# A change to a kernel

A Trainium2 kernel in Tile for eight cores. Each change is traced through the code before it is run; then its result is given, and at the end why.

## The inputs

From the reference program:

~~~python
D_MODEL = 1024
BATCH = 1
SEQ = 512
DEPTH = 2
D_FF = ((8 * D_MODEL // 3 + 127) // 128) * 128
FFN_HALF = 0.5
N_SUB = 3
ML_HEADS = 4
ML_QK = D_MODEL // 2
ML_V = D_MODEL
ML_DK = ML_QK // ML_HEADS
ML_DV = ML_V // ML_HEADS
ML_CHUNK = 64
ML_IN = 2 * ML_QK + 2 * ML_V + 2 * ML_HEADS
MB_EXPAND = 2
MB_DI = MB_EXPAND * D_MODEL
MB_HEADDIM = 64
MB_HEADS = MB_DI // MB_HEADDIM
MB_GROUPS = 4
MB_HPG = MB_HEADS // MB_GROUPS
MB_STATE = 128
MB_CONV = 4
MB_CHUNK = 128
MB_CONV_DIM = MB_DI + 2 * MB_GROUPS * MB_STATE
MB_IN = 2 * MB_DI + 2 * MB_GROUPS * MB_STATE + MB_HEADS
N_MLSTM_LAYERS = (DEPTH + 1) // 2
N_MAMBA_LAYERS = DEPTH // 2
EPS = 1e-6
kernel_name = "hybrid_mlstm_mamba2_macaron_adaln"
_drawn_inputs = setup_float32
def setup_float32(seed: int = 0) -> dict:
    key = jax.random.key(0)
    ks = jax.random.split(key, 24)
    D = D_MODEL
    nrm = lambda k, shape, fan_in: jax.random.normal(k, shape, jnp.float32) * (fan_in ** -0.5)
    u_dt = jax.random.uniform(ks[17], (N_MAMBA_LAYERS, MB_HEADS), jnp.float32)
    dt0 = jnp.exp(u_dt * (math.log(0.1) - math.log(1e-3)) + math.log(1e-3))
    ig_b = 0.5 * jax.random.normal(ks[12], (N_MLSTM_LAYERS, ML_HEADS), jnp.float32)
    fg_b = 3.0 + 3.0 * jax.random.uniform(ks[13], (N_MLSTM_LAYERS, ML_HEADS), jnp.float32)
    return {
        "x": jax.random.normal(ks[0], (BATCH, SEQ, D), jnp.float32),
        "c": jax.random.normal(ks[1], (BATCH, D), jnp.float32),
        "ada_w": 0.5 * nrm(ks[2], (DEPTH, D, 3 * N_SUB * D), D),
        "ada_b": 0.02 * jax.random.normal(ks[3], (DEPTH, 3 * N_SUB * D), jnp.float32),
        "norm_pre": 1.0 + 0.1 * jax.random.normal(ks[4], (DEPTH, N_SUB, D), jnp.float32),
        "norm_post": 1.0 + 0.1 * jax.random.normal(ks[5], (DEPTH, N_SUB, D), jnp.float32),
        "ffn_w1": nrm(ks[6], (DEPTH, 2, D, D_FF), D),
        "ffn_w3": nrm(ks[7], (DEPTH, 2, D, D_FF), D),
        "ffn_w2": nrm(ks[8], (DEPTH, 2, D_FF, D), D_FF),
        "ml_w_in": nrm(ks[9], (N_MLSTM_LAYERS, D, ML_IN), D),
        "ml_b_gate": jnp.concatenate([ig_b, fg_b], axis=-1),
        "ml_norm_w": 1.0 + 0.1 * jax.random.normal(ks[10], (N_MLSTM_LAYERS, ML_V), jnp.float32),
        "ml_w_out": nrm(ks[11], (N_MLSTM_LAYERS, ML_V, D), ML_V),
        "mb_w_in": nrm(ks[14], (N_MAMBA_LAYERS, D, MB_IN), D),
        "mb_conv_w": nrm(ks[15], (N_MAMBA_LAYERS, MB_CONV, MB_CONV_DIM), MB_CONV),
        "mb_conv_b": 0.02 * jax.random.normal(ks[16], (N_MAMBA_LAYERS, MB_CONV_DIM), jnp.float32),
        "mb_dt_bias": dt0 + jnp.log(-jnp.expm1(-dt0)),
        "mb_A_log": jnp.log(jax.random.uniform(ks[18], (N_MAMBA_LAYERS, MB_HEADS), jnp.float32, 1.0, 16.0)),
        "mb_D": 1.0 + 0.1 * jax.random.normal(ks[19], (N_MAMBA_LAYERS, MB_HEADS), jnp.float32),
        "mb_norm_w": 1.0 + 0.1 * jax.random.normal(ks[20], (N_MAMBA_LAYERS, MB_DI), jnp.float32),
        "mb_w_out": nrm(ks[21], (N_MAMBA_LAYERS, MB_DI, D), MB_DI),
    }
def setup_float32(seed=0):
    import zlib
    import numpy as np
    out = dict(_drawn_inputs(seed))
    spreads = {}
    factors = {'mb_conv_b': 8.0, 'mb_D': 2.941}
    for name, (base, spread) in spreads.items():
        noise = np.random.default_rng([zlib.crc32(name.encode()), seed]).standard_normal(out[name].shape)
        drawn = base * np.exp(spread * noise) if base else spread * noise
        out[name] = __import__('jax').numpy.asarray(drawn.astype(out[name].dtype))
    for name, factor in factors.items():
        out[name] = (out[name] * factor).astype(out[name].dtype)
    return out
def setup_inputs():
    return {k: jnp.asarray(v).astype(jnp.bfloat16) for k, v in setup_float32(0).items()}
~~~

## The kernel

This version passes the check below. Parts that the changes do not touch are left out, as marked.

~~~python
from concourse import bass, mybir
import concourse.tile as tile
BF = mybir.dt.bfloat16
F32 = mybir.dt.float32
I32 = mybir.dt.int32
AF = mybir.ActivationFunctionType
OP = mybir.AluOpType
AX = mybir.AxisListType
ALL = [list(range(8))]
EPS = 1e-6
EPS_HI = 1.0223388671875e-3
EPS_LO = 1024 * EPS - EPS_HI
NH = 2
TOK = 512 // NH
OWN = TOK // 8
NT = TOK // 128
KF = (128, 128, 96)
def input_shard_spec():
    a = ("core_a", "core_b", "hbm")
    return {
# ... lines 21 to 27 left out
        "mb_dt_bias": (None, a),
        "mb_A_log": (None, a),
        "mb_D": (None, a),
# ... lines 31 to 36 stand in the diff
        self.const, self.work, self.psum = const, work, psum
        self.pid = self.nc.sync.partition_id()
    def sb(self, shape, dt, name, **kw):
        return self.const.tile(shape, dt, name=name, **kw)
    def wk(self, shape, dt, name, tag=None, **kw):
        return self.work.tile(shape, dt, name=name, tag=tag or name, **kw)
    def ps(self, shape, dt=F32, name="mm", tag=None, **kw):
        return self.psum.tile(shape, dt, name=name, tag=tag or name, **kw)
    def gate(self, dmas, inst):
        if inst is None:
            return
        for d in dmas:
            self.tc.add_manual_dep(
                d.ins,
                inst.ins.name,
                mybir.DependencyInfo(mybir.DependencyClass.Sync, mybir.DependencyReason.DATA),
                reason="paced load",
            )
# ... lines 55 to 61 left out
    def sigmoid(self, x, tag, bias=None):
        nc = self.nc
        m, n = x.shape[0], x.shape[-1]
        c = self.wk([128, n], F32, tag + "c")[0:m, :]
        v = self.wk([128, n], F32, tag)[0:m, :]
        if bias is None:
            nc.vector.tensor_scalar(c, x, -80.0, None, OP.max)
        else:
            nc.vector.tensor_scalar(c, x, bias, -80.0, OP.add, OP.max)
        nc.scalar.activation(v, c, AF.Exp, scale=-1.0)
        nc.scalar.activation(v, v, AF.Ln, bias=1.0)
        nc.scalar.activation(v, v, AF.Exp, scale=-1.0)
        return c, v
    def consts(self):
        nc = self.nc
        self.ident = self.sb([128, 128], BF, "ident")
        self.identf = self.sb([128, 128], F32, "identf")
        self.trif = self.sb([128, 128], F32, "trif")
        self.trib = self.sb([128, 128], BF, "trib")
        self.negm = self.sb([128, 128], BF, "negm")
        self.onesb = self.sb([128, 128], BF, "onesb")
# ... lines 83 to 101 left out
    def load_x(self):
        nc, pid = self.nc, self.pid
        xs = self.sb([8 * 8, 1024], BF, "xs")
        for h in range(NH):
            nc.sync.dma_start(out=xs[h * OWN:(h + 1) * OWN, :],
                              in_=self.ins["x"][0, bass.ds(pid * OWN + h * TOK, OWN), :])
        pt = self.ps([128, 8, 64], BF, "xT", tag="mm")
        for c in range(8):
            nc.tensor.transpose(pt[:, c, :], xs[:, c * 128:(c + 1) * 128], self.ident[0:64, 0:64])
        self.x = []
        for h in range(NH):
            t = self.sb([128, 8, OWN], F32, f"x{h}")
            nc.vector.tensor_copy(t[:], pt[:, :, h * OWN:(h + 1) * OWN])
            self.x.append(t)
    def rows(self, srcs, name):
        n = sum(k for _, k in srcs)
        st = self.sb([n, 128], BF, name + "_r")
        o = 0
        for ap, k in srcs:
            self.nc.sync.dma_start(out=st[o:o + k, :], in_=ap)
            o += k
        return st, n, name
    def cols(self, rows):
        nc = self.nc
        st, n, name = rows
        pt = self.ps([128, n], BF, name + "_p", tag="mm")
# ... lines 128 to 132 left out
        ins, nc = self.ins, self.nc
# ... lines 134 to 139 left out
        ins = self.ins
# ... lines 141 to 152 left out
    def mods(self, l, s, adaw, out):
# ... lines 154 to 160 left out
        mg = self.sb([128, 8, 24], F32, f"mg{l}{s}")
        with tc.collective(replica_groups=ALL, shared_outs=[mg[:]], sems=1, stream="m") as cc:
            inc = cc.remote_dma_broadcast_einops(mg[:], mp[:], remote_sem=cc.sems[0], repeat="R p f -> S p R f")
            cc.wait_inc(cc.sems[0], inc, acquire=[mg[:]])
# ... lines 165 to 172 left out
        G = self.sb([128, 8], F32, f"G{l}{s}")
# ... lines 174 to 181 left out
    def pre(self, h, mods, sub, mixer, ha):
        nc, tc = self.nc, self.tc
        x = self.x[h]
        sq = self.wk([128, 8, OWN], BF, f"sqx{h}")
# ... lines 186 to 194 left out
        _, m, _ = mods[sub]
# ... lines 196 to 201 left out
        with tc.collective(replica_groups=ALL, shared_outs=[t[:]], sems=1, stream=f"h{h}") as cc:
            inc = cc.remote_dma_broadcast_einops(t[:], hm[:], remote_sem=cc.sems[0], repeat=pat)
            cc.wait_inc(cc.sems[0], inc, acquire=[t[:]])
        ha[h] = t
        yield
    def a2a(self, h, part, width):
        tc = self.tc
        rec = self.wk([128, 8, width], BF, f"rec{h}", tag=f"rec{h}")
        with tc.collective(replica_groups=ALL, shared_outs=[rec[:]], sems=1, stream=f"h{h}") as cc:
            inc = cc.remote_dma_broadcast_einops(rec[:], part[:], remote_sem=cc.sems[0],
                                                 rearrange="R p S f -> S p R f")
            cc.wait_inc(cc.sems[0], inc, acquire=[rec[:]])
        return rec
    def post(self, h, rec, mod, scaled, hook):
        nc = self.nc
        _, _, G = mod
# ... lines 218 to 224 stand in the diff
            rf = rec[:].rearrange("p (g e) f -> p g e f", e=2)
            s8 = self.wk([128, 4, 2 * OWN], F32, f"s8{h}")
# ... lines 227 to 249 stand in the diff
        nc.vector.tensor_tensor(y[:], y[:], r[:].unsqueeze(1).to_broadcast([128, 8, OWN]), OP.mult)
        x = self.x[h]
        nc.vector.tensor_tensor(x[:], x[:], y[:], OP.add)
    def down(self, h, srcs, wts, part, W, split=False):
        nc = self.nc
        pv = part[:, :, 0:8 * OWN].rearrange("p s (c f) -> p c s f", c=8)
        pds = {}
        K = len(srcs)
        def mm(d, e, k):
            c = 2 * d + e
            nc.tensor.matmul(pds[d][:, e, :], lhsT=wts[k][:, c * 128:(c + 1) * 128], rhs=srcs[k],
# ... lines 261 to 285 left out
        nc, ins = self.nc, self.ins
# ... lines 287 to 292 left out
        b += [nc.sync.dma_start(out=t2[:, 0:2, :], in_=w2[0:256, :].rearrange("(c p) f -> p c f", p=128)),
              nc.sync.dma_start(out=t2[0:96, 2, :], in_=w2[256:352, :])]
        return (lambda: (t1, t3, t2)), a, b
# ... lines 296 to 306 stand in the diff
            p = self.ps([128, TOK], F32, "up", tag=tag)
# ... lines 308 to 321 stand in the diff
        out[h] = self.a2a(h, part, 8 * OWN)
        yield
    def load_ml(self):
        nc, ins, pid = self.nc, self.ins, self.pid
        w = ins["ml_w_in"][0].rearrange("(c p) f -> p c f", p=128)
        hd = pid // 2
# ... lines 328 to 331 left out
        wo = self.sb([128, 1024], BF, "ml_wo")
        gt = self.sb([128, 8, 8], BF, "ml_gt")
        bg = self.sb([128, 2], BF, "ml_bg")
        nw = self.sb([128, 1], BF, "ml_nw")
        ds = [
            nc.sync.dma_start(out=q[:], in_=w[:, :, bass.ds(hd * 128, 128)]),
            nc.sync.dma_start(out=k[:], in_=w[:, :, bass.ds(hd * 128 + 512, 128)]),
            nc.sync.dma_start(out=v[:, :, 0:128], in_=w[:, :, bass.ds(pid * 128 + 1024, 128)]),
            nc.sync.dma_start(out=v[:, :, 128:129], in_=w[:, :, bass.ds(hd + 3072, 1)]),
            nc.sync.dma_start(out=v[:, :, 129:130], in_=w[:, :, bass.ds(hd + 3076, 1)]),
            nc.sync.dma_start(out=o[:], in_=w[:, :, bass.ds(pid * 128 + 2048, 128)]),
            nc.sync.dma_start(out=wo[:], in_=ins["ml_w_out"][0]),
            nc.sync.dma_start(out=bg[:, 0:1], in_=ins["ml_b_gate"][0:1, bass.ds(hd, 1)].to_broadcast([128, 1])),
            nc.sync.dma_start(out=bg[:, 1:2], in_=ins["ml_b_gate"][0:1, bass.ds(hd + 4, 1)].to_broadcast([128, 1])),
            nc.sync.dma_start(out=nw[:], in_=ins["ml_norm_w"][0, :].rearrange("(p o) -> p o", o=1)),
        ]
        ws = self.sb([128, 1024], BF, "ml_ws")
        def prep():
# ... lines 350 to 357 stand in the diff
            self.nc.tensor.matmul(p[0:m, :], lhsT=w[:, c, :], rhs=ha[:, c, :, :], start=(c == 0), stop=(c == 7))
        return p
    def toks(self, ha, c, j):
        n = 128 // OWN
        return ha[:, c, n * j:n * (j + 1), :].rearrange("p r f -> p (r f)")
    def mlstm(self, h, ha, wt, out, st):
        nc = self.nc
# ... lines 365 to 391 stand in the diff
        nc.scalar.activation(ab[:], gat[:, 1, :], AF.Abs)
        nc.scalar.activation(ab[:], ab[:], AF.Exp, scale=-1.0)
        nc.scalar.activation(ab[:], ab[:], AF.Ln, bias=1.0)
# ... lines 395 to 400 stand in the diff
            for i, l in enumerate(prev):
                nc.tensor.matmul(pF[:, j:j + 1], lhsT=self.onesf[:], rhs=l, start=(i == 0), stop=False)
            nc.tensor.matmul(pF[:, j:j + 1], lhsT=self.trif[:], rhs=lf[:, j:j + 1], start=(len(prev) == 0), stop=True)
        F = self.wk([128, NT], F32, f"Fcol_{h}")
        nc.vector.tensor_copy(F[:], pF[:])
        u = self.sb([128, NT], F32, f"u{h}")
# ... lines 407 to 478 stand in the diff
        if bias is None:
            nc.vector.tensor_scalar(sv[:], pss[:], scale, 0.5 * EPS, OP.mult, OP.add)
        else:
            nc.vector.scalar_tensor_tensor(sv[:], pss[:], scale, bias[:], OP.mult, OP.add)
        ss = sv[:].rearrange("p (s f) -> p s f", s=8)
        nc.vector.tensor_copy(hi, ss)
        nc.vector.tensor_tensor(part[:, :, 9 * OWN:10 * OWN], ss, hi, OP.subtract)
        yield from self.down(h, gs, wts, part, W)
        out[h] = self.a2a(h, part, W)
        yield
    def load_mb(self):
        nc, ins, pid = self.nc, self.ins, self.pid
        w = ins["mb_w_in"][0].rearrange("(c p) f -> p c f", p=128)
        grp = pid // 2
        ds = []
# ... lines 494 to 497 left out
        B = self.sb([128, 8, 128], BF, "mb_B")
        C = self.sb([128, 8, 128], BF, "mb_C")
        dtw = self.sb([128, 8, 4], BF, "mb_dt")
        wo = self.sb([128, 2, 1024], BF, "mb_wo")
        ld(x[:], w[:, :, bass.ds(pid * 256 + 2048, 256)])
        ld(B[:], w[:, :, bass.ds(grp * 128 + 4096, 128)])
        ld(C[:], w[:, :, bass.ds(grp * 128 + 4608, 128)])
        ld(dtw[:], w[:, :, bass.ds(pid * 4 + 5120, 4)])
        ld(z[:], w[:, :, bass.ds(pid * 256, 256)])
        ld(wo[:], ins["mb_w_out"][0].rearrange("(c p) f -> p c f", p=128))
        ws = self.sb([128, 2, 1024], BF, "mb_ws")
# ... lines 509 to 517 stand in the diff
        ds = []
        def ld(out, in_):
            ds.append(nc.sync.dma_start(out=out, in_=in_))
        rows = self.sb([22, 128], BF, "mb_rows")
        for r, (name, lead) in enumerate((("mb_conv_w", 4), ("mb_conv_b", 1))):
            base = 16 * r
            for k in range(lead):
                src = (lambda st, n: ins[name][0, k, bass.ds(st, n)]) if lead == 4 else (
                    lambda st, n: ins[name][0, bass.ds(st, n)])
                ld(rows[base + 4 * k:base + 4 * k + 2, :], src(pid * 256, 256).rearrange("(c p) -> c p", p=128))
# ... lines 528 to 535 left out
    def prep_mb(self):
        nc = self.nc
        rows, hv = self.mb_rows
        pt = self.ps([128, 22], BF, "mb_rp", tag="sm")
        nc.tensor.transpose(pt[:], rows[:], self.ident[0:22, 0:22])
        cols = self.sb([128, 22], F32, "mb_cols")
        nc.vector.tensor_copy(cols[:], pt[:])
        diag = self.sb([128, 16, 128], BF, "mb_diag")
        for i in range(16):
            nc.vector.tensor_scalar(diag[:, i, :], self.ident[:], cols[:, i:i + 1], None, OP.mult)
        dtb = self.sb([128, 4], F32, "mb_dtb")
        nc.vector.tensor_copy(dtb[:], hv[:, 0, :])
        A = self.sb([128, 4], F32, "mb_A")
        nc.scalar.activation(A[:], hv[:, 1, :], AF.Exp)
        nc.vector.tensor_scalar(A[:], A[:], -1.0, None, OP.mult)
        Dc = self.sb([128, 2], F32, "mb_Dc")
        for j in range(2):
            for e in range(2):
                nc.vector.tensor_copy(Dc[64 * e:64 * e + 64, j:j + 1], hv[64 * e:64 * e + 64, 2, 2 * j + e:2 * j + e + 1])
# ... lines 555 to 565 stand in the diff
        ab = self.wk([128, NT, 4], F32, f"dab{h}")
        nc.scalar.activation(ab[:], dr[:], AF.Abs)
        nc.scalar.activation(ab[:], ab[:], AF.Exp, scale=-1.0)
        nc.scalar.activation(ab[:], ab[:], AF.Ln, bias=1.0)
# ... lines 570 to 576 stand in the diff
        else:
            nc.vector.tensor_copy(pre[:, :, 0:3], st["pre"][:, :, TOK:TOK + 3])
# ... lines 579 to 616 stand in the diff
        nc.vector.tensor_scalar(na[:], a[:, 0:NT, :], -1.0, None, OP.mult)
        hi = self.wk([128, NT, 4], BF, f"ahi{h}")
# ... lines 619 to 635 stand in the diff
                o = pr[:, b, :]
                nc.tensor.matmul(o, lhsT=hi[:, j, hd:hd + 1].to_broadcast([128, 128]), rhs=self.ident[:], start=True, stop=False)
# ... lines 638 to 659 stand in the diff
        for i in range(NT):
            n = NT - i
# ... lines 662 to 678 stand in the diff
            if h < NH - 1:
# ... lines 680 to 696 stand in the diff
                hd = 2 * c + e
                o = py[64 * e:64 * e + 64, :]
                b = 0
                for i in range(NT):
                    n = NT - i
                    nc.tensor.matmul(o[:, i * 128:], lhsT=xdt[:, i, hd * 64:(hd + 1) * 64], rhs=Wm[:, hd, b:b + n, :],
                                     start=(i == 0), stop=(i == NT - 1 and not h))
# ... lines 704 to 720 stand in the diff
                nc.vector.tensor_tensor(xw[:], xdt[:, j, :].rearrange("p (h d) -> p h d", h=4),
                                        wsd[:, j, :].unsqueeze(2).to_broadcast([128, 4, 64]), OP.mult)
                nc.tensor.matmul(pst[:], lhsT=btok[j][:], rhs=xw[:].rearrange("p h d -> p (h d)"), start=(j == 0), stop=(j == NT - 1))
# ... lines 724 to 748 stand in the diff
            tc.tile_pool(name="psum", bufs=1, space=bass.MemoryType.PSUM) as psum:
        PS = {"mm": 4, "acc": 2, "sm": 1, "ch": 1}
# ... lines 751 to 757 stand in the diff
        net.consts()
        net.load_small()
        subs = [(l, s) for l in range(2) for s in range(3)]
        ada, wts, late = {}, {}, {}
        def load(sub, inst):
            ada[sub], a = net.load_ada(*sub)
            if sub[1] == 1:
                wts[sub], b, late[sub] = net.load_ml() if sub[0] == 0 else net.load_mb()
            else:
# ... lines 767 to 774 stand in the diff
        next(first)
        net.gate(net.w1_load, net.mod_out)
        net.load_cols()
        st = {"lf": [], "u": [], "M": [], "k": [], "v": []}
        ha = {}
        pres = [net.pre(h, mods, subs[0], False, ha) for h in range(NH)]
        for p in pres:
            next(p)
        for _ in first:
            pass
        for h in range(NH):
            for _ in pres[h]:
                pass
            if h == 0:
                net.gate(late[0, 0][0:1], net.pre_out)
        def chain(h, rec, l, s, nxt, hook):
            yield from net.post(h, rec, mods[l, s], s == 1, hook)
            if nxt:
                yield from net.pre(h, mods, nxt, nxt[1] == 1, ha)
# ... lines 794 to 807 stand in the diff
            out, gens = {}, {}
# ... lines 809 to 819 stand in the diff
                    if h == 0 and nxt:
                        net.gate(late[nxt], inst)
                    if h == 0 and n == 1:
                        net.gate(net.load_mb_rows(), inst)
                    if h == 1 and n + 2 < len(subs):
# ... lines 825 to 830 stand in the diff
                        pass
                    pend = None
                if t == "A":
                    next(gen(0), None)
                elif t == "B":
                    next(gen(1), None)
                elif t == "p" and pend:
                    next(pend, None)
                elif t == "q":
# ... lines 840 to 853 stand in the diff
                    net.gate(late[0, 0][1:], net.mark)
                elif t == "l":
                    load(nxt, net.mark)
            for h in range(NH):
                for _ in gen(h):
                    pass
            for _ in mine:
                pass
            pend = chain(1, out[1], l, s, nxt, hook(1))
        for _ in pend:
            pass
~~~

## The check

Each version is built for the chip and then run in the instruction-level simulator with its race detector on. The run must end, and the outputs must be finite and agree with the reference within bounds. A version can fail by a data race, a semaphore race, a deadlock, NaN or inf, wrong values, a read of memory that it has not written, or a refusal by the build. The simulator fills memory that was never written with NaN and refuses most reads of bytes that still belong to an earlier tile. Tile gives a tile its slot at its first write; tiles of one tag take their slots in the order in which the code first writes them, while other ready work may be reordered; a deadlock over slots is found when the kernel is built.

## Change 1, to the kernel above

~~~diff
--- before.py
+++ after.py
@@ -31,6 +31,8 @@
         "mb_norm_w": (None, a),
         "mb_w_out": (None, a, None),
     }
+class Weights(tuple):
+    prep = None
 class Net:
     def __init__(self, tc, ins, outs, const, work, psum):
         self.tc, self.nc, self.ins, self.out = tc, tc.nc, ins, outs[0]
@@ -218,7 +220,7 @@
         W = 8 * OWN
         y = self.wk([128, 8, OWN], F32, f"y{h}")
         pt = self.ps([128, W], F32, "ych", tag="ch")
-        py = pt[:]
+        py = pt[:].rearrange("p (c f) -> p c f", c=8)
         if not scaled:
             slots = [rec[:, r, :] for r in range(8)]
         else:
@@ -227,23 +229,23 @@
             nc.vector.tensor_tensor(s8[:], rf[:, :, 0, W:W + 2 * OWN], rf[:, :, 1, W:W + 2 * OWN], OP.add)
             s4 = self.wk([128, 4, OWN], F32, f"s4{h}")
             nc.vector.tensor_tensor(s4[:], s8[:, :, 0:OWN], s8[:, :, OWN:2 * OWN], OP.add)
+            t4 = self.wk([128, 4, W], BF, f"t4{h}")
+            nc.vector.tensor_tensor(t4[:], rf[:, :, 0, 0:W], rf[:, :, 1, 0:W], OP.add)
             l4 = self.wk([128, 4, OWN], F32, f"l4{h}")
             nc.scalar.activation(l4[:], s4[:], AF.Ln)
             rb = self.wk([128, 4, OWN], BF, f"rb{h}")
             nc.scalar.activation(rb[:], l4[:], AF.Exp, scale=-0.5)
-            t4 = self.wk([128, 4, W], BF, f"t4{h}")
-            nc.vector.tensor_tensor(t4[:], rf[:, :, 0, 0:W], rf[:, :, 1, 0:W], OP.add)
+            yield
             t4v = t4[:].rearrange("p g (c f) -> p g c f", c=8)
             nc.vector.tensor_tensor(t4v, t4v, rb[:].unsqueeze(2).to_broadcast([128, 4, 8, OWN]), OP.mult)
             slots = [t4[:, r, :] for r in range(4)]
         for i, v in enumerate(slots):
-            m = nc.tensor.matmul(py, lhsT=self.ident[:], rhs=v, start=(i == 0), stop=(i == len(slots) - 1))
+            m = nc.tensor.matmul(pt[:], lhsT=self.ident[:], rhs=v, start=(i == 0), stop=(i == len(slots) - 1))
             if i == 0 and hook:
                 hook(m)
         sq = self.wk([128, 8, OWN], BF, f"sqy{h}")
-        nc.scalar.activation(sq[:], py.rearrange("p (c f) -> p c f", c=8), AF.Square)
-        nc.vector.tensor_tensor(y[:], py.rearrange("p (c f) -> p c f", c=8),
-                                G[:].unsqueeze(2).to_broadcast([128, 8, OWN]), OP.mult)
+        nc.scalar.activation(sq[:], py, AF.Square)
+        nc.vector.tensor_tensor(y[:], py, G[:].unsqueeze(2).to_broadcast([128, 8, OWN]), OP.mult)
         yield
         ss = self.ps([128, OWN], F32, "ssy", tag="sm")
         r = self.rsqrt(self.meansq(ss[:], sq, OWN), OWN, f"y{h}")
@@ -296,11 +298,13 @@
     def ffn(self, h, ha, wt, out, w1_first=False):
         nc = self.nc
         t1, t3, t2 = wt
-        gs, sg = {}, {}
+        gs, pend = {}, {}
         steps = [(f, e) for f in range(3) for e in range(2)]
+        tags = ["acc", "acc", "mm", "mm", "acc", "acc"]
         if w1_first:
             steps = [(f, e) for e in range(2) for f in range(3)]
-        tags = ["acc", "acc", "mm", "mm", "acc", "acc"] if not w1_first else ["acc", "mm", "acc", "mm", "mm", "acc"]
+            tags = ["acc", "mm", "acc", "mm", "mm", "acc"]
+        todo = []
         for (f, e), tag in zip(steps, tags):
             m = KF[f]
             w = t3 if e else t1
@@ -308,14 +312,24 @@
             for c in range(8):
                 self.mark = nc.tensor.matmul(p[0:m, :], lhsT=w[:, c, f * 128:f * 128 + m], rhs=ha[:, :, c, :],
                                              start=(c == 0), stop=(c == 7))
+            yield
+            def product(f=f, m=m, p=p):
+                c, sg = pend[f]
+                nc.vector.tensor_tensor(sg, sg, c, OP.mult)
+                g = self.wk([128, TOK], BF, f"g{f}{h}")
+                nc.vector.tensor_tensor(g[0:m, :], sg, p[0:m, :], OP.mult)
+                gs[f] = g[0:m, :]
             if e == 0:
-                c, sg[f] = self.sigmoid(p[0:m, :], f"sig{f}")
-                nc.vector.tensor_tensor(sg[f], sg[f], c, OP.mult)
+                pend[f] = self.sigmoid(p[0:m, :], f"sig{f}")
+                for t in todo:
+                    t()
+                todo = []
+            elif f == 2 or w1_first:
+                for t in todo + [product]:
+                    t()
+                todo = []
             else:
-                g = self.wk([128, TOK], BF, f"g{f}{h}")
-                nc.vector.tensor_tensor(g[0:m, :], sg[f], p[0:m, :], OP.mult)
-                gs[f] = g[0:m, :]
-            yield
+                todo.append(product)
         gs = [gs[f] for f in range(3)]
         part = self.wk([128, 8, 8 * OWN], BF, f"part{h}", tag=f"part{h}")
         yield from self.down(h, gs, [t2[0:m, k, :] for k, m in enumerate(KF)], part, 8 * OWN, True)
@@ -350,8 +364,9 @@
             nwf = self.sb([128, 1], F32, "ml_nwf")
             nc.vector.tensor_copy(nwf[:], nw[:])
             nc.vector.tensor_scalar(ws[:], wo[:], nwf[:], None, OP.mult)
-            return q, k, v, o, ws, bg
-        return prep, ds[0:2], ds[2:]
+        w = Weights((q, k, v, o, ws, bg))
+        w.prep = prep
+        return w, ds[0:2], ds[2:]
     def proj(self, ha, w, name, m=128):
         p = self.ps([128, TOK], F32, name, tag="mm")
         for c in range(8):
@@ -365,27 +380,15 @@
         wq, wk_, wv, wo, wout, bg = wt
         T0 = h * NT
         gat = self.wk([128, 2, NT], F32, f"gat_{h}")
-        vs = []
+        pvs = []
         for j in range(NT):
             pv = self.ps([128, 130], F32, "pv", tag="mm")
             for c in range(8):
                 nc.tensor.matmul(pv[:], lhsT=self.toks(ha, c, j), rhs=wv[:, c, :], start=(c == 0), stop=(c == 7))
-            v = self.sb([128, 128], BF, f"v{T0 + j}")
-            nc.vector.tensor_tensor(gat[:, :, j], pv[:, 128:130], bg[:], OP.add)
-            nc.scalar.activation(v[:], pv[:, 0:128], AF.Identity)
-            vs.append(v)
-        yield
-        pq = self.proj(ha, wq, "pq")
-        q = self.sb([128, TOK], BF, f"q{h}")
-        nc.scalar.activation(q[:], pq[:], AF.Identity, scale=128 ** -0.5)
-        yield
-        pk = self.proj(ha, wk_, "pk")
-        k = self.sb([128, TOK], BF, f"k{h}")
-        nc.vector.tensor_copy(k[:], pk[:])
-        yield
-        po = self.proj(ha, wo, "po")
-        _, so = self.sigmoid(po[:], f"sig{h}")
-        yield
+            pvs.append(pv)
+        yield
+        for j in range(NT):
+            nc.vector.tensor_tensor(gat[:, :, j], pvs[j][:, 128:130], bg[:], OP.add)
         lf = self.sb([128, NT], F32, f"lf{h}")
         ab = self.wk([128, NT], F32, f"lfa_{h}")
         mn = self.wk([128, NT], F32, f"lfm_{h}")
@@ -395,6 +398,19 @@
         nc.vector.tensor_scalar(mn[:], gat[:, 1, :], 0.0, None, OP.min)
         nc.vector.tensor_tensor(lf[:], mn[:], ab[:], OP.subtract)
         st["lf"].append(lf)
+        vs = []
+        for j in range(NT):
+            v = self.sb([128, 128], BF, f"v{T0 + j}")
+            nc.scalar.activation(v[:], pvs[j][:, 0:128], AF.Identity)
+            vs.append(v)
+        pq = self.proj(ha, wq, "pq")
+        yield
+        q = self.sb([128, TOK], BF, f"q{h}")
+        nc.scalar.activation(q[:], pq[:], AF.Identity, scale=128 ** -0.5)
+        pk = self.proj(ha, wk_, "pk")
+        yield
+        k = self.sb([128, TOK], BF, f"k{h}")
+        nc.vector.tensor_copy(k[:], pk[:])
         pF = self.ps([128, NT], F32, "pF", tag="sm")
         for j in range(NT):
             prev = [st["lf"][t // NT][:, t % NT:t % NT + 1] for t in range(T0 + j)]
@@ -407,72 +423,82 @@
         nc.vector.tensor_tensor(u[:], gat[:, 0, :], F[:], OP.subtract)
         st["u"].append(u)
         yield
+        po = self.proj(ha, wo, "po")
+        yield
         prow = self.ps([128, 2, TOK], F32, "prow", tag="mm")
         for i, col in enumerate((u, F)):
             for j in range(NT):
                 nc.tensor.matmul(prow[:, i, j * 128:(j + 1) * 128], lhsT=col[:, j:j + 1].to_broadcast([128, 128]),
                                  rhs=self.identf[:], start=True, stop=True)
         yield
+        so_c = self.wk([128, TOK], F32, f"sig{h}c")
+        nc.vector.tensor_scalar(so_c[:], po[:], -80.0, None, OP.max)
         M = self.sb([128, TOK], F32, f"M{h}")
         init = 0.0 if h == 0 else st["M"][h - 1][:, TOK - 1:TOK]
         nc.vector.tensor_tensor_scan(M[:], prow[:, 0, :], self.zero[:], init, OP.max, OP.max)
         st["M"].append(M)
         em = self.wk([128, TOK], F32, f"em_{h}")
         nc.vector.tensor_tensor(em[:], prow[:, 1, :], M[:], OP.add)
-        nc.scalar.activation(em[:], em[:], AF.Exp, scale=-1.0)
-        nc.vector.tensor_scalar(em[:], em[:], 1e15, None, OP.min)
         st["k"].append(k)
         st["v"] += vs
-        pn = self.ps([128, TOK], F32, "pn", tag="acc")
-        pd = self.ps([128, TOK], F32, "pden", tag="acc")
         S = T0 + NT
+        pscs = []
         for i in range(S):
             off = max(0, (i - T0)) * 128
-            n = TOK - off
             psc = self.ps([128, TOK], F32, "psc", tag="mm")
             kt = st["k"][i // NT][:, (i % NT) * 128:(i % NT + 1) * 128]
             nc.tensor.matmul(psc[:, off:], lhsT=kt, rhs=q[:, off:], start=True, stop=True)
+            pscs.append(psc)
+        yield
+        Es, Ps = [], []
+        for i in range(S):
+            off = max(0, (i - T0)) * 128
             ui = st["u"][i // NT][:, i % NT:i % NT + 1]
-            E = self.wk([128, TOK], F32, f"E_{h}")
-            dg = off + (128 if i >= T0 else 0)
-            if dg < TOK:
-                nc.scalar.activation(E[:, dg:], M[:, dg:], AF.Exp, scale=-1.0, bias=ui)
+            E = self.wk([128, TOK], F32, f"E{i}_{h}")
             if i >= T0:
-                ex = self.wk([128, 128], F32, f"ex_{h}")
+                ex = self.wk([128, 128], F32, f"ex{i - T0}_{h}")
                 nc.vector.tensor_scalar(ex[:], M[:, off:off + 128], ui, 0.0, OP.subtract, OP.max)
                 nc.scalar.activation(E[:, off:off + 128], ex[:], AF.Exp, scale=-1.0)
-                nc.vector.tensor_tensor(E[:, off:off + 128], E[:, off:off + 128], self.trif[:], OP.mult)
-            P = self.wk([128, TOK], BF, f"P_{h}")
-            nc.vector.tensor_tensor(P[:, off:], psc[:, off:], E[:, off:], OP.mult)
-            nc.tensor.matmul(pn[:, off:], lhsT=st["v"][i][:], rhs=P[:, off:], start=(i == 0), stop=(i == S - 1))
-            nc.tensor.matmul(pd[:, off:], lhsT=self.onesb[:], rhs=P[:, off:], start=(i == 0), stop=(i == S - 1))
-            yield
+                off += 128
+            if off < TOK:
+                nc.scalar.activation(E[:, off:], M[:, off:], AF.Exp, scale=-1.0, bias=ui)
+            Es.append(E)
+        for i in range(S):
+            off = max(0, (i - T0)) * 128
+            if i >= T0:
+                nc.vector.tensor_tensor(Es[i][:, off:off + 128], Es[i][:, off:off + 128], self.trif[:], OP.mult)
+            P = self.wk([128, TOK], BF, f"P{i}_{h}")
+            nc.vector.tensor_tensor(P[:, off:], pscs[i][:, off:], Es[i][:, off:], OP.mult)
+            Ps.append(P)
+        nc.scalar.activation(em[:], em[:], AF.Exp, scale=-1.0)
+        so = self.wk([128, TOK], F32, f"sig{h}")
+        nc.scalar.activation(so[:], so_c[:], AF.Exp, scale=-1.0)
+        nc.scalar.activation(so[:], so[:], AF.Ln, bias=1.0)
+        nc.scalar.activation(so[:], so[:], AF.Exp, scale=-1.0)
+        nc.vector.tensor_scalar(em[:], em[:], 1e15, None, OP.min)
+        pn = self.ps([128, TOK], F32, "pn", tag="acc")
+        pd = self.ps([128, TOK], F32, "pden", tag="acc")
+        for i in range(S):
+            off = max(0, (i - T0)) * 128
+            nc.tensor.matmul(pn[:, off:], lhsT=st["v"][i][:], rhs=Ps[i][:, off:], start=(i == 0), stop=(i == S - 1))
+            nc.tensor.matmul(pd[:, off:], lhsT=self.onesb[:], rhs=Ps[i][:, off:], start=(i == 0), stop=(i == S - 1))
+        yield
+        sq = self.wk([128, TOK], BF, f"hsq0_{h}")
+        nc.scalar.activation(sq[:], pn[:], AF.Square)
+        gb = self.wk([128, TOK], BF, f"gt0_{h}")
+        nc.vector.tensor_tensor(gb[:], pn[:], so[:], OP.mult)
         den = self.wk([128, TOK], F32, f"den_{h}")
         nc.scalar.activation(den[:], pd[:], AF.Abs)
         nc.vector.tensor_tensor(den[:], den[:], em[:], OP.max)
         nc.vector.scalar_tensor_tensor(den[:], den[:], 0.5 * EPS, den[:], OP.mult, OP.mult)
-        hT = self.wk([128, TOK], F32, f"hT_{h}")
-        nc.scalar.activation(hT[:], pn[:], AF.Identity)
-        yield from self.gated_out(h, [hT[:]], [so], [wout[:]], 1.0 / 256, den, out)
-    def gated_out(self, h, hs, gates, wts, scale, bias, out):
+        yield from self.gated_out(h, [gb[:]], [sq[:]], [wout[:]], 1.0 / 256, den, out)
+    def gated_out(self, h, gs, sqs, wts, scale, bias, out):
         nc = self.nc
         W = 8 * OWN + 2 * OWN
         part = self.wk([128, 8, W], BF, f"partx{h}", tag=f"part{h}")
-        pss = self.ps([128, TOK], F32, "pss", tag="sm")
-        gs = []
-        for i, (t, g) in enumerate(zip(hs, gates)):
-            if g is None:
-                gb = self.wk([128, TOK], BF, f"gt{i}_{h}")
-                nc.vector.tensor_copy(gb[:], t)
-                sq = self.wk([128, TOK], BF, f"hsq{i}_{h}")
-                nc.scalar.activation(sq[:], t, AF.Square)
-            else:
-                sq = self.wk([128, TOK], BF, f"hsq{i}_{h}")
-                nc.scalar.activation(sq[:], t, AF.Square)
-                gb = self.wk([128, TOK], BF, f"gt{i}_{h}")
-                nc.vector.tensor_tensor(gb[:], t, g, OP.mult)
-            nc.tensor.matmul(pss[:], lhsT=self.onesb[:], rhs=sq[:], start=(i == 0), stop=(i == len(hs) - 1))
-            gs.append(gb[:])
+        pss = self.ps([128, TOK], F32, "pss", tag="acc")
+        for i, sq in enumerate(sqs):
+            nc.tensor.matmul(pss[:], lhsT=self.onesb[:], rhs=sq, start=(i == 0), stop=(i == len(sqs) - 1))
         yield
         hi = part[:, :, 8 * OWN:9 * OWN]
         sv = self.wk([128, TOK], F32, f"ssv{h}")
@@ -509,9 +535,9 @@
         def prep():
             for i in range(2):
                 nc.vector.tensor_scalar(ws[:, i, :], wo[:, i, :], self.mbc[0][:, 20 + i:21 + i], None, OP.mult)
-            cols, diag, dtb, A, Dc = self.mbc
-            return x, z, B, C, dtw, ws, cols, diag, dtb, A, Dc
-        return prep, ds[0:1], ds[1:]
+        w = Weights((x, z, B, C, dtw, ws))
+        w.prep = prep
+        return w, ds[0:1], ds[1:]
     def load_mb_rows(self):
         nc, ins, pid = self.nc, self.ins, self.pid
         grp = pid // 2
@@ -555,11 +581,13 @@
         self.mbc = cols, diag, dtb, A, Dc
     def mamba(self, h, ha, wt, out, st):
         nc = self.nc
-        wx, wz, wB, wC, wdt, wout, cols, diag, dtb, A, Dc = wt
-        pdt = self.ps([128, NT, 4], F32, "pdt", tag="sm")
+        wx, wz, wB, wC, wdt, wout = wt
+        cols, diag, dtb, A, Dc = self.mbc
+        pdt = self.ps([128, NT, 4], F32, "pdt", tag="acc")
         for j in range(NT):
             for c in range(8):
                 nc.tensor.matmul(pdt[:, j, :], lhsT=self.toks(ha, c, j), rhs=wdt[:, c, :], start=(c == 0), stop=(c == 7))
+        yield
         dr = self.wk([128, NT, 4], F32, f"dr{h}")
         nc.vector.tensor_tensor(dr[:], pdt[:], dtb[:].unsqueeze(1).to_broadcast([128, NT, 4]), OP.add)
         dt = self.wk([128, NT, 4], F32, f"dt{h}")
@@ -570,7 +598,6 @@
         nc.vector.scalar_tensor_tensor(dt[:], dr[:], 0.0, ab[:], OP.max, OP.add)
         dA = self.wk([128, NT, 4], F32, f"dA{h}")
         nc.vector.tensor_tensor(dA[:], dt[:], A[:].unsqueeze(1).to_broadcast([128, NT, 4]), OP.mult)
-        yield
         pre = self.sb([128, 4, TOK + 3], BF, f"pre{h}")
         if h == 0:
             nc.vector.memset(pre[:, :, 0:3], 0.0)
@@ -579,38 +606,51 @@
         st["pre"] = pre
         xc = self.sb([128, 4, TOK], BF, f"xc{h}")
         ws = (wx[:, :, 0:128], wx[:, :, 128:256], wB[:], wC[:])
+        pp, cs, sz = {}, {}, {}
         def proj(i):
-            pp = self.proj(ha, ws[i], "pp")
+            pp[i] = self.proj(ha, ws[i], "pp")
+        def evac(i):
             if i % 2:
-                nc.vector.tensor_copy(pre[:, i, 3:], pp[:])
+                nc.vector.tensor_copy(pre[:, i, 3:], pp[i][:])
             else:
-                nc.scalar.activation(pre[:, i, 3:], pp[:], AF.Identity)
+                nc.scalar.activation(pre[:, i, 3:], pp[i][:], AF.Identity)
         def conv(i):
-            pc = self.ps([128, TOK], F32, "pconv", tag="mm")
+            pp[i] = pc = self.ps([128, TOK], F32, "pconv", tag="mm")
             for k in range(4):
                 nc.tensor.matmul(pc[:], lhsT=diag[:, 4 * k + i, :], rhs=pre[:, i, k:k + TOK], start=(k == 0), stop=(k == 3))
-            c, sg = self.sigmoid(pc[:], f"sig{2 * h + i % 2}", cols[:, 16 + i:17 + i])
-            nc.vector.tensor_tensor(xc[:, i, :], c, sg, OP.mult)
-        sz = []
+        def act(i):
+            cs[i] = self.sigmoid(pp[i][:], f"sig{2 * h + i % 2}", cols[:, 16 + i:17 + i])
+        def fin(i):
+            nc.vector.tensor_tensor(xc[:, i, :], cs[i][0], cs[i][1], OP.mult)
         def gate(i):
-            c, sg = self.sigmoid(self.proj(ha, wz[:, :, i * 128:(i + 1) * 128], "pz")[:], f"sig{2 * h + i % 2}")
+            pp[i] = self.proj(ha, wz[:, :, i * 128:(i + 1) * 128], "pz")
+        def gact(i):
+            cs[i] = self.sigmoid(pp[i][:], f"sig{2 * h + i % 2}")
+        def gfin(i):
             s = self.wk([128, TOK], BF, f"sz{i}{h}", tag=f"g{i}{h}")
-            nc.vector.tensor_tensor(s[:], c, sg, OP.mult)
-            sz.append(s)
+            nc.vector.tensor_tensor(s[:], cs[i][0], cs[i][1], OP.mult)
+            sz[i] = s
         proj(2)
         yield
+        evac(2)
         proj(3)
         yield
+        evac(3)
         conv(2)
         proj(0)
         yield
-        pa = self.ps([128, NT + 1, 4], F32, "pa", tag="sm")
+        evac(0)
+        act(2)
+        pa = self.ps([128, NT + 1, 4], F32, "pa", tag="acc")
         for j in range(NT + 1):
             n = min(j, NT)
             for i in range(n):
                 nc.tensor.matmul(pa[:, j, :], lhsT=self.onesf[:], rhs=dA[:, i, :], start=(i == 0), stop=(j == NT and i == n - 1))
             if j < NT:
                 nc.tensor.matmul(pa[:, j, :], lhsT=self.trif[:], rhs=dA[:, j, :], start=(n == 0), stop=True)
+        conv(3)
+        proj(1)
+        yield
         a = self.wk([128, NT + 1, 4], F32, f"acol{h}")
         nc.vector.tensor_copy(a[:], pa[:])
         na = self.wk([128, NT, 4], F32, f"nacol{h}")
@@ -619,17 +659,18 @@
         lo = self.wk([128, NT, 4], BF, f"alo{h}")
         nc.vector.tensor_copy(hi[:], a[:, 0:NT, :])
         nc.vector.tensor_tensor(lo[:], a[:, 0:NT, :], hi[:], OP.subtract)
-        conv(3)
-        proj(1)
-        yield
+        if h < NH - 1:
+            wsd = self.wk([128, NT, 4], F32, "wsd")
+            nc.vector.tensor_tensor(wsd[:], a[:, NT:NT + 1, :].to_broadcast([128, NT, 4]), a[:, 0:NT, :], OP.subtract)
+            nc.scalar.activation(wsd[:], wsd[:], AF.Exp)
+        evac(1)
+        act(3)
         conv(0)
-        yield
-        conv(1)
-        yield
         blocks = [(i, j) for i in range(NT) for j in range(i, NT)]
         NB = len(blocks)
         Wm = self.wk([128, 4, NB, 128], BF, f"Wm{h}")
         cex = self.wk([128, 4, TOK], BF, f"cex{h}") if h else None
+        prs = {}
         def rows(hd):
             pr = self.ps([128, NB, 128], F32, "prw", tag="mm")
             for b, (i, j) in enumerate(blocks):
@@ -638,22 +679,33 @@
                 nc.tensor.matmul(o, lhsT=lo[:, j, hd:hd + 1].to_broadcast([128, 128]), rhs=self.ident[:], start=False, stop=(i != j))
                 if i == j:
                     nc.tensor.matmul(o, lhsT=self.ident[:], rhs=self.negm[:], start=False, stop=True)
+            pr2 = None
+            if h:
+                pr2 = self.ps([128, TOK], F32, "prw2", tag="mm")
+                for j in range(NT):
+                    o = pr2[:, j * 128:(j + 1) * 128]
+                    nc.tensor.matmul(o, lhsT=hi[:, j, hd:hd + 1].to_broadcast([128, 128]), rhs=self.ident[:], start=True, stop=False)
+                    nc.tensor.matmul(o, lhsT=lo[:, j, hd:hd + 1].to_broadcast([128, 128]), rhs=self.ident[:], start=False, stop=True)
+            prs[hd] = pr, pr2
+        def exps(hd):
+            pr, pr2 = prs[hd]
             b = 0
             for i in range(NT):
                 n = NT - i
                 nc.scalar.activation(Wm[:, hd, b:b + n, :], pr[:, b:b + n, :], AF.Exp, bias=na[:, i, hd:hd + 1])
                 b += n
             if h:
-                pr2 = self.ps([128, TOK], F32, "prw2", tag="mm")
-                for j in range(NT):
-                    o = pr2[:, j * 128:(j + 1) * 128]
-                    nc.tensor.matmul(o, lhsT=hi[:, j, hd:hd + 1].to_broadcast([128, 128]), rhs=self.ident[:], start=True, stop=False)
-                    nc.tensor.matmul(o, lhsT=lo[:, j, hd:hd + 1].to_broadcast([128, 128]), rhs=self.ident[:], start=False, stop=True)
                 nc.scalar.activation(cex[:, hd, :], pr2[:], AF.Exp)
+        yield
+        act(0)
+        fin(2)
+        conv(1)
         rows(0)
         yield
-        rows(1)
-        yield
+        exps(0)
+        fin(3)
+        act(1)
+        fin(0)
         cb = self.wk([128, NB, 128], BF, f"cb{h}")
         pcb = self.ps([128, NB, 128], F32, "pcb", tag="mm")
         b0 = 0
@@ -662,17 +714,30 @@
             nc.tensor.matmul(pcb[:, b0:b0 + n, :], lhsT=xc[:, 2, i * 128:(i + 1) * 128], rhs=xc[:, 3, i * 128:TOK],
                              start=True, stop=True)
             b0 += n
+        rows(1)
+        yield
         nc.vector.tensor_copy(cb[:], pcb[:])
+        exps(1)
         rows(2)
         yield
+        exps(2)
+        fin(1)
+        v = Wm[:, 0:2]
+        nc.vector.tensor_tensor(v, v, cb[:].unsqueeze(1).to_broadcast([128, 2, NB, 128]), OP.mult)
         rows(3)
         yield
+        exps(3)
         xdt = self.wk([128, NT, 256], BF, f"xdt{h}")
-        btok = []
+        pxs = []
         for j in range(NT):
             px = self.ps([128, 3, 128], BF, "px", tag="mm")
             for i in range(3):
                 nc.tensor.transpose(px[:, i, :], xc[:, i, j * 128:(j + 1) * 128], self.ident[:])
+            pxs.append(px)
+        yield
+        btok = []
+        for j in range(NT):
+            px = pxs[j]
             nc.vector.tensor_tensor(
                 xdt[:, j, :].rearrange("p (h d) -> p h d", h=4), px[:, 0:2, :].rearrange("p c (h d) -> p (c h) d", h=2),
                 dt[:, j, :].unsqueeze(2).to_broadcast([128, 4, 64]), OP.mult)
@@ -680,17 +745,18 @@
                 bt = self.wk([128, 128], BF, f"btok{j}{h}")
                 nc.scalar.activation(bt[:], px[:, 2, :], AF.Identity)
                 btok.append(bt)
-        yield
-        for p in range(2):
-            v = Wm[:, 2 * p:2 * p + 2]
-            nc.vector.tensor_tensor(v, v, cb[:].unsqueeze(1).to_broadcast([128, 2, NB, 128]), OP.mult)
+        gate(0)
+        yield
+        gact(0)
+        v = Wm[:, 2:4]
+        nc.vector.tensor_tensor(v, v, cb[:].unsqueeze(1).to_broadcast([128, 2, NB, 128]), OP.mult)
         if h:
             nc.vector.tensor_tensor(cex[:], cex[:], xc[:, 3, :].unsqueeze(1).to_broadcast([128, 4, TOK]), OP.mult)
-        gate(0)
-        yield
         gate(1)
         yield
-        ys, gates = [], []
+        gact(1)
+        gfin(0)
+        pys = []
         for c in range(2):
             py = self.ps([128, TOK], F32, "py", tag="acc")
             for e in range(2):
@@ -704,17 +770,24 @@
                     b += n
                 if h:
                     nc.tensor.matmul(o, lhsT=st["state"][:, hd * 64:(hd + 1) * 64], rhs=cex[:, hd, :], start=False, stop=True)
-            y = self.wk([128, TOK], F32, f"ym{c}{h}", tag=f"{('em', 'E')[c]}_{h}")
-            nc.vector.scalar_tensor_tensor(y[:], xc[:, c, :], Dc[:, c:c + 1], py[:], OP.mult, OP.add)
-            nc.vector.tensor_tensor(y[:], y[:], sz[c][:], OP.mult)
-            ys.append(y[:])
-            gates.append(None)
-        yield
+            pys.append(py)
+        yield
+        ys = []
+        gs, sqs = [], []
+        for c in range(2):
+            y = self.wk([128, TOK], F32, f"ym{c}{h}", tag=f"{('em', 'E0')[c]}_{h}")
+            nc.vector.scalar_tensor_tensor(y[:], xc[:, c, :], Dc[:, c:c + 1], pys[c][:], OP.mult, OP.add)
+            if c == 1:
+                gfin(1)
+            gb = self.wk([128, TOK], BF, f"gt{c}_{h}")
+            nc.vector.tensor_tensor(gb[:], y[:], sz[c][:], OP.mult)
+            sq = self.wk([128, TOK], BF, f"hsq{c}_{h}")
+            nc.scalar.activation(sq[:], gb[:], AF.Square)
+            gs.append(gb[:])
+            sqs.append(sq[:])
+        yield from self.gated_out(h, gs, sqs, [wout[:, 0, :], wout[:, 1, :]], 1.0 / 512, None, out)
         if h < NH - 1:
             assert h == 0 and NH == 2
-            wsd = self.wk([128, NT, 4], F32, "wsd")
-            nc.vector.tensor_tensor(wsd[:], a[:, NT:NT + 1, :].to_broadcast([128, NT, 4]), a[:, 0:NT, :], OP.subtract)
-            nc.scalar.activation(wsd[:], wsd[:], AF.Exp)
             pst = self.ps([128, 256], F32, "pst", tag="mm")
             for j in range(NT):
                 xw = self.wk([128, 4, 64], BF, f"xw{j}")
@@ -724,25 +797,26 @@
             state = self.sb([128, 256], BF, f"state{h}")
             nc.vector.tensor_copy(state[:], pst[:])
             st["state"] = state
-        yield from self.gated_out(h, ys, gates, [wout[:, 0, :], wout[:, 1, :]], 1.0 / 512, None, out)
+            yield
     def finish(self, h):
         nc, tc = self.nc, self.tc
-        yield
         xb = self.wk([128, 8, OWN], BF, f"hm{h}")
         nc.vector.tensor_copy(xb[:], self.x[h][:])
-        xa = self.wk([128, 8, 8, OWN], BF, f"hall{h}")
+        yield
+        pt = self.ps([128, 2, 128], BF, "pot", tag="ch")
+        for c in range(8):
+            b = OWN * (c // 2)
+            nc.tensor.transpose(pt[b:b + OWN, c % 2, :], xb[:, c, :], self.ident[:])
+        o = self.wk([128, 256], BF, f"ot{h}")
+        nc.vector.tensor_copy(o[:], pt[:].rearrange("p c f -> p (c f)"))
+        xa = self.wk([128, 8, 256], BF, f"xa{h}", tag=f"hall{h}")
         with tc.collective(replica_groups=ALL, shared_outs=[xa[:]], sems=1, stream=f"h{h}") as cc:
-            inc = cc.remote_dma_broadcast_einops(xa[:], xb[:], remote_sem=cc.sems[0], repeat="R p c f -> S p c R f")
+            inc = cc.remote_dma_broadcast_einops(xa[:], o[:], remote_sem=cc.sems[0], repeat="R p f -> S p R f")
             cc.wait_inc(cc.sems[0], inc, acquire=[xa[:]])
-        for j in range(NT):
-            o = self.wk([128, 8, 128], BF, "ot")
-            pt = self.ps([128, 8, 128], BF, "pot", tag="mm")
-            for c in range(8):
-                nc.tensor.transpose(pt[:, c, :], xa[:, c, (128 // OWN) * j:(128 // OWN) * (j + 1), :].rearrange("p r f -> p (r f)"), self.ident[:])
-            nc.scalar.activation(o[:, 0:4], pt[:, 0:4], AF.Identity)
-            nc.vector.tensor_copy(o[:, 4:8], pt[:, 4:8])
-            r0 = h * TOK + j * 128
-            nc.sync.dma_start(out=self.out[0, r0:r0 + 128, :], in_=o[:].rearrange("p c f -> p (c f)"))
+        for q in range(4):
+            nc.sync.dma_start(out=self.out[0, h * TOK:(h + 1) * TOK, q * 256:(q + 1) * 256].rearrange("(r p) f -> p r f", r=8),
+                              in_=xa[q * OWN:(q + 1) * OWN])
+        yield
 def kernel(tc, ins, outs):
     with tc.tile_pool(name="const", bufs=1) as const, \
             tc.tile_pool(name="work", bufs=1) as work, \
@@ -751,7 +825,7 @@
         orig = psum.tile
         net = Net(tc, ins, outs, const, work, psum)
         net.ps = lambda shape, dt=F32, name="mm", tag=None: orig(shape, dt, name=name, tag=tag or name, bufs=PS[tag or name])
-        with tc.manual_schedule(engines={mybir.EngineType.PE}):
+        with tc.manual_schedule(engines={mybir.EngineType.PE, mybir.EngineType.DVE, mybir.EngineType.Activation}):
             drive(tc, net)
 def drive(tc, net):
     if True:
@@ -767,8 +841,8 @@
                 wts[sub], b, late[sub] = net.load_ffn(sub[0], sub[1] // 2)
             net.gate(a + b, inst)
             net.w1_load = b
+        net.load_x()
         load(subs[0], None)
-        net.load_x()
         net.load_cols_dma()
         mods = {}
         first = net.mods(0, 0, ada[0, 0], mods)
@@ -794,14 +868,13 @@
             else:
                 yield from net.finish(h)
         PLAN = {
-            "f0": "AwAAlAAAmAA" + "BBBqBqBBqBB",
-            "f": "AAApApAAmpAA" + "BBBqBqBBqBB",
-            "fr": "AAApApAArmpAA" + "BBBqBqBBqBB",
-            "l": "AAApApAmApAABABABBBBqBBqBBqBB",
-            "m": "AAApApAApAmAAABABABABABABABABBBBqBBqBqBBBB",
+            "f0": "AwAAlAAAmAA" + "BBBMqBqBBqBB",
+            "f": "AAApApAAmpAA" + "BBBMqBqBBqBB",
+            "fr": "AAApApAArmpAA" + "BBBMqBqBBqBB",
+            "l": "AAApApPAAmpAAA" + "BABABMBBqBBqBqBqBB",
+            "m": "AAApApAPApAmAAA" + "BABABABABABMABBBqBqBBqBqBBBB",
         }
         pend = None
-        ready = {subs[0]: wts[subs[0]]()}
         for n, (l, s) in enumerate(subs):
             nxt = subs[n + 1] if n + 1 < len(subs) else None
             kind = ("f0" if n == 0 else "fr" if n == 2 else "f") if s != 1 else ("l" if l == 0 else "m")
@@ -809,11 +882,11 @@
             def gen(h):
                 if h not in gens:
                     if s != 1:
-                        gens[h] = net.ffn(h, ha[h], ready[l, s], out, n == 0 and h == 0)
+                        gens[h] = net.ffn(h, ha[h], wt, out, n == 0 and h == 0)
                     elif l == 0:
-                        gens[h] = net.mlstm(h, ha[h], ready[l, s], out, st)
+                        gens[h] = net.mlstm(h, ha[h], wt, out, st)
                     else:
-                        gens[h] = net.mamba(h, ha[h], ready[l, s], out, st)
+                        gens[h] = net.mamba(h, ha[h], wt, out, st)
                 return gens[h]
             def hook(h, n=n, nxt=nxt):
                 def f(inst):
@@ -825,6 +898,7 @@
                         load(subs[n + 2], inst)
                 return f
             mine, mg = None, None
+            wt = wts[l, s]() if s != 1 else wts[l, s]
             for t in PLAN[kind] + "!":
                 if t in "B!" and pend:
                     for _ in pend:
@@ -840,14 +914,16 @@
                     if mine is None:
                         for _ in gens[0]:
                             pass
-                        for _ in mg or ():
-                            pass
                         mine = chain(0, out[0], l, s, nxt, hook(0))
                     next(mine, None)
                 elif t == "m" and nxt:
                     mg = net.mods(*nxt, ada[nxt], mods)
                     next(mg)
-                    ready[nxt] = wts[nxt]()
+                elif t == "M" and nxt:
+                    for _ in mg:
+                        pass
+                elif t == "P":
+                    wt.prep()
                 elif t == "r":
                     net.prep_mb()
                 elif t == "w":
~~~

### Trace

1. Hunks in diff order:
   - `Weights`: a tuple subclass that carries `prep`.
   - `post`: `py` becomes a view of `pt`; `t4` moves earlier and a `yield` is added.
   - `ffn`: products are deferred through `todo`; PSUM tags `acc`/`mm`, work tags `sig{f}`.
   - `load_ml`/`load_mb`: return `Weights`.
   - `mlstm`: split into stages, tags `E{i}_{h}`, `P{i}_{h}`, `ex{i - T0}_{h}`; in `gated_out`, `pss` goes from `sm` to `acc`.
   - `gated_out`: receives ready products and squares.
   - `mamba`: `pdt` and `pa` move to `acc`; `evac`/`act`/`fin`/`gate`/`gact`/`gfin` are staged; `rows` splits off `exps`; the state moves after `gated_out`.
   - `finish`: transposes before the broadcast, tag `ch`, tile `xa` under `hall{h}`.
   - `kernel`: manual order now also covers DVE and Activation.
   - `drive`: `load_x` moves up, new `PLAN`, `M` and `P` tokens.

2. `Weights`. Setting `w.prep` works because a plain tuple subclass has an instance dictionary. The name `w` is reused only after the loads have been issued. `wt.prep()` runs at `P`. In "l" that follows four A's; the first matmul on `wout` is in `down`, after the ninth A. In "m", `P` follows five A's, and `prep` reads `self.mbc`, set at `r` in pass n=2. Both are written before they are read.

3. `post`. `pt` is [128, 256] F32 and `py` is [128, 8, 32]. `G` broadcast to [128, 8, 32] matches. `t4` is written before the multiply and the matmul. Closed.

4. `ffn`, ordinary order. Trip 0 (f=0, e=0) takes `acc`; trip 1 (f=0, e=1) takes the second `acc` and appends its product. Trip 2 takes `mm`; after its yield, sigmoid runs and then the product of f=0, which frees `acc`. Trip 4 takes `acc` again, after that product. Trip 5 runs its own product at once. With `w1_first` the tags are acc, mm, acc, mm, mm, acc; at trip 5 the `acc` of trip 0 has long been read by its sigmoid. `product` binds `f`, `m`, `p` by default arguments, so its values are right.

5. `mlstm` slots, with TOK=256 and NT=2. For h=1, S=4, so four `psc` tiles fill all four `mm` slots. Does an earlier `mm` tile have its reader later in the code? `po` is read by `so_c` and `prow` by the scan and `em`, all emitted before the first `psc`. The `psc` are held across a yield at the seventh B; the plan puts one `q` there. The first `q` stopped after `rb`, so this one resumes in `post` with `ych` on tag `ch`. It takes no `mm`. The `hook` issues loads and gates. Closed.

6. `acc` in `mlstm`: `pn` and `pden` take both slots, then `pss` wants one. The readers `sq`, `gb`, `den` precede the `pss` matmul. Closed. The tags inside `down` and `mods` are in left-out lines.

7. `mlstm` coverage: for i=2, h=1, `off`=0, the diagonal fills E[0:128], then `off` becomes 128 and the tail fills E[128:256]. For i=3, E[128:256] is filled, and reads start at 128. No unwritten byte is read.

8. `finish`. OWN=32, so b is 0, 32, 64, 96; each transpose puts [32, 128] at `pt[b:b+32, c % 2, :]`. The Trainium skill's PSUM page says a 2-byte transpose overwrites and that even, aligned runs land at their own addresses; these runs are 128 elements. `o` holds feature block c=2q+(c%2) on partitions 32q to 32q+31, and the output writes columns q*256 onward with rows r*32+p, matching `load_x`. `xa` needs 8*256*2=4096 bytes, the same as the old `hall{h}`. Values agree.

9. `mamba` PSUM. For h=1 the seventh stage holds `conv(1)`, `prw`, `prw2`: three `mm` tiles. The eighth stage's `exps(0)` and `act(1)` read them before `pcb` and two more. `pp[i]` is overwritten by `conv(i)` only after `evac(i)`. Closed for PSUM.

10. `mamba` work tags. `act(i)` calls `self.sigmoid(pp[i][:], f"sig{2 * h + i % 2}", ...)`, which allocates `c` under `tag + "c"` and `v` under `tag`. The pool is `tc.tile_pool(name="work", bufs=1)`, and `wk` adds no `bufs`. So for h=0, i=2 and i=0 share the single slots `sig0c` and `sig0`; i=3 and i=1 share `sig1c` and `sig1`.

11. Does every `fin` come before the next `act` of its tag? In code order:
   - fifth stage: `act(2)` fills `sig0c`, `sig0`;
   - sixth stage: `act(3)` fills `sig1c`, `sig1`;
   - seventh stage: `act(0)`, then `fin(2)`;
   - eighth stage: `fin(3)`, then `act(1)`, then `fin(0)`.

   The `sig1` pair is in a sound order. The `sig0` pair is not: `act(0)` begins with `nc.vector.tensor_scalar(c, x, bias, -80.0, ...)` into a new `sig0c` tile, while `fin(2)`, `nc.vector.tensor_tensor(xc[:, i, :], cs[i][0], cs[i][1], OP.mult)`, still has to read the old one.

12. Could the scheduler put `fin(2)` ahead? Both are VectorE instructions, and the change adds `mybir.EngineType.DVE` to `manual_schedule`, so the engine keeps the code order. The `tensor_scalar` of `act(0)` needs the slot of `sig0c`; its release needs `fin(2)`; `fin(2)` stands behind that `tensor_scalar` on the same engine. The cycle closes. The former `conv` emitted the sigmoid and its product together, so it had no such span.

13. Does anything between the two break the cycle? The sixth stage has `evac(1)`, `act(3)`, `conv(0)` and no `fin`. No other line reads or drops `cs[2]`. The plan's tokens between A's emit other work, never `fin(2)`.

14. Remaining: `gact(0)` reuses `sig0` after `fin(0)`, and `gact(1)` reuses `sig1` after `fin(1)`; both are sound. The added SBUF is a few KiB, and its total cannot be formed from the printed lines.

15. Weighing: the cycle over `sig0c` in `mamba` is fixed by the printed order and does not depend on timing. It is met while the build allocates slots, before any value is computed. The left-out lines of `down` and `mods` could add faults but cannot remove this one. The forecast is a deadlock over a slot, found by the build.

Verdict before the run: it deadlocks (chance of passing: 4 in 100).

### Result

The version deadlocked.

~~~text
concourse.bass_interp.DeadlockException: Deadlock detected!
Tile sig0c_2158 (needed by I-2160, InstTensorScalarPtr from kernel.py::72) is waiting for a slot of tag 'sig0c' (without tag= or offset=, a tile's tag is its name) of pool 'work' (bufs=1); all of that tag's slots are held by sig0c_2085.
If the tiles on a line above must be live at the same time, raise bufs= for their tag or give some of them another tag.
Core 0, ins I-2035, InstDMACopy from kernel.py::294 deadlocked waiting for instruction I-2605, InstMatmult from kernel.py::243 to complete in instruction I-2035
Core 0, ins I-2036, InstDMACopy from kernel.py::295 deadlocked waiting for instruction I-2605, InstMatmult from kernel.py::243 to complete in instruction I-2036
Core 0, ins I-2037, InstDMACopy from kernel.py::296 deadlocked waiting for instruction I-2605, InstMatmult from kernel.py::243 to complete in instruction I-2037
Core 0, ins I-2161, InstActivation from kernel.py::73 deadlocked waiting for instruction I-2160, InstTensorScalarPtr from kernel.py::72 to complete in instruction I-2161
Core 0, ins I-2162, InstActivation from kernel.py::74 deadlocked waiting for instruction I-2161, InstActivation from kernel.py::73 to complete in instruction I-2162
Core 0, ins I-2163, InstActivation from kernel.py::75 deadlocked waiting for instruction I-2162, InstActivation from kernel.py::74 to complete in instruction I-2163
Core 0, ins I-2164, InstTensorTensor from kernel.py::624 deadlocked waiting for instruction I-2160, InstTensorScalarPtr from kernel.py::72 to start in instruction I-2164
Core 0, ins I-2205, InstTensorCopy from kernel.py::162 deadlocked waiting for instruction I-2164, InstTensorTensor from kernel.py::624 to start in instruction I-2205
Core 0, ins I-2209, InstRemoteDMABroadcastHostgenTriggerAnt from kernel.py::165 deadlocked waiting for instruction I-2205, InstTensorCopy from kernel.py::162 to complete in instruction I-2209
Core 0, ins I-2210, InstRemoteWaitInc from kernels/tile_own_c9
~~~

## Trying a fix

Steps 10 to 12 found this fault: I-2160 is the tensor_scalar of act(0), held by sig0c_2085, and I-2164 is fin(2), queued behind it. The repair emits fin(2) first; this keeps the staging, and the other sigmoid pairs are already ordered.

~~~diff
--- before.py
+++ after.py
@@ -698,6 +698,6 @@
                 nc.scalar.activation(cex[:, hd, :], pr2[:], AF.Exp)
         yield
+        fin(2)
         act(0)
-        fin(2)
         conv(1)
         rows(0)
~~~

With fin(2) first on VectorE, its inputs come from act(2), emitted two stages earlier, so both sig0c and sig0 are released before act(0) writes them. Both halves use the same body, so sig2 is mended as well. No tile or byte is added. The remaining risk is a later cycle that this one hid: acc is shared by py, pa and pss when the halves interleave, though the readers of py wait for nothing behind pa, and the tags in down are left out. Chance of passing: 77 in 100.

The patched version passed the check.

The run confirms that writing `fin(2)` ahead of `act(0)` clears the cycle and that no further fault stops the check; the patched version was not run on a chip. The patch cures the fault and keeps the staging. It gives up nothing but the start of `act(0)` ahead of `fin(2)`, which one slot never allowed. The message also offers more slots or another tag, the first of which would take more of the work pool; neither was tried. The tags in `down` remain unread, as the forecast says.

## Why change 1 failed

The rule is that, where the last read of a tile in a single-slot tag and the first write of the next tile of that tag go to one engine in manual order, the read has to be written first. The same cycle arises across engines where the read stands behind work that waits for that write. It comes from the message together with the code. Before the change, `conv` wrote the sigmoid and its product together, so no second tile of the tag could be asked for in between, and VectorE was not under manual order.

On a chip. The build stops while the instructions are being ordered, so no program exists and nothing reaches a chip.

The trace in hindsight. The forecast of the trace was right. Steps 10 to 12 decided it: one slot for `sig0c`, `act(0)` ahead of `fin(2)`, and VectorE in written order. The first result settles that the manual order does hold `fin(2)` back, and the pass of the patched version settles that nothing else in the change stops the check.

Step 9's count of three `mm` tiles holds for what the seventh stage writes and leaves unread. It does not mention `conv(0)`, written to `mm` in the sixth stage; `act(0)` reads that tile in the seventh stage before `conv(1)` is written, and even with it there are four, the tag's limit.

Step 4 did not count the `sig{f}` tags. Step 3 rested on left-out lines around `G`, step 6 on those of `down` and `mods`. The patched version bears out the `Weights`, `finish` and `mlstm` closings in simulation only.

To carry over. When a fused produce-and-consume step is split into stages and its engine is put under manual order, check for each single-slot tag that the last read of the old tile does not stand behind the first write of the next, on that engine or behind work on another engine that waits for that write.
